# Row-statistic broadcast through DRAM, earlier norm statistics and RG-LRU gate-weight loads, and a folded LRU sum of squares

A Trainium2 kernel in Tile, reviewed for correctness before it was run.

## The reference

~~~python
import jax, jax.numpy as jnp
from jax import lax
import numpy as np
D_MODEL = 2048
BATCH = 1
SEQ = 512
DEPTH = 1
N_HEADS = 8
N_KV_HEADS = 2
HEAD_DIM = 128
ATTN_WIDTH = N_HEADS * HEAD_DIM
KV_WIDTH = N_KV_HEADS * HEAD_DIM
Q_BLOCK = 128
ROPE_THETA = 10000.0
ROPE_PAIRS = HEAD_DIM // 4
GRID_W = 64
LRU_WIDTH = D_MODEL // 2
LRU_BLOCKS = 8
LRU_BW = LRU_WIDTH // LRU_BLOCKS
LRU_C = 8.0
CONV_W = 4
CONV_PAD = (2, 1)
MIX_WIDTH = ATTN_WIDTH + LRU_WIDTH
IN_WIDTH = ATTN_WIDTH + 2 * KV_WIDTH + ATTN_WIDTH + 2 * LRU_WIDTH
SPLITS = (ATTN_WIDTH,
          ATTN_WIDTH + KV_WIDTH,
          ATTN_WIDTH + 2 * KV_WIDTH,
          2 * ATTN_WIDTH + 2 * KV_WIDTH,
          2 * ATTN_WIDTH + 2 * KV_WIDTH + LRU_WIDTH)
EPS = 1e-6
kernel_name = "hymba_griffin_axialrope_hybrid_block"
def rms_norm(x, w):
    xf = x.astype(jnp.float32)
    y = xf * lax.rsqrt(jnp.mean(xf * xf, axis=-1, keepdims=True) + EPS)
    return (y * w.astype(jnp.float32)).astype(x.dtype)
def axial_rope_tables(seq_len):
    rows = seq_len // GRID_W
    row = jnp.repeat(jnp.arange(rows, dtype=jnp.float32), GRID_W)
    col = jnp.tile(jnp.arange(GRID_W, dtype=jnp.float32), rows)
    inv_freq = ROPE_THETA ** (-jnp.arange(ROPE_PAIRS, dtype=jnp.float32) / ROPE_PAIRS)
    ang_r = row[:, None] * inv_freq[None, :]
    ang_c = col[:, None] * inv_freq[None, :]
    return jnp.cos(ang_r), jnp.sin(ang_r), jnp.cos(ang_c), jnp.sin(ang_c)
def rope_half(x, cos, sin):
    c = cos[None, :, None, :]
    s = sin[None, :, None, :]
    x1, x2 = jnp.split(x, 2, axis=-1)
    return jnp.concatenate([x1 * c - x2 * s, x2 * c + x1 * s], axis=-1)
def apply_axial_rope(x, tables):
    cr, sr, cc, sc = tables
    xf = x.astype(jnp.float32)
    x_row, x_col = jnp.split(xf, 2, axis=-1)
    out = jnp.concatenate([rope_half(x_row, cr, sr), rope_half(x_col, cc, sc)], axis=-1)
    return out.astype(x.dtype)
def attention_group(q, k, v, q_norm_w, k_norm_w):
    B, S, _ = q.shape
    G = N_HEADS // N_KV_HEADS
    tables = axial_rope_tables(S)
    q = rms_norm(q.reshape(B, S, N_HEADS, HEAD_DIM), q_norm_w)
    k = rms_norm(k.reshape(B, S, N_KV_HEADS, HEAD_DIM), k_norm_w)
    q = apply_axial_rope(q, tables)
    k = apply_axial_rope(k, tables)
    v = v.reshape(B, S, N_KV_HEADS, HEAD_DIM)
    scale = HEAD_DIM ** -0.5
    nb = S // Q_BLOCK
    q_blocks = q.reshape(B, nb, Q_BLOCK, N_KV_HEADS, G, HEAD_DIM).transpose(1, 0, 3, 4, 2, 5)
    k_t = k.transpose(0, 2, 1, 3)
    v_t = v.transpose(0, 2, 1, 3)
    def block(qb):
        s = jnp.einsum('bkgqd,bksd->bkgqs', qb.astype(jnp.float32), k_t.astype(jnp.float32)) * scale
        p = jax.nn.softmax(s, axis=-1)
        return jnp.einsum('bkgqs,bksd->bkgqd', p, v_t.astype(jnp.float32)).astype(q.dtype)
    out = lax.map(block, q_blocks)
    return out.transpose(1, 0, 4, 2, 3, 5).reshape(B, S, ATTN_WIDTH)
def block_diag(x, w):
    B, S, _ = x.shape
    xb = x.reshape(B, S, LRU_BLOCKS, LRU_BW)
    return jnp.einsum('bsnc,ncd->bsnd', xb, w).reshape(B, S, LRU_WIDTH)
def linear_scan(a, b, reverse):
    def op(c1, c2):
        a1, b1 = c1
        a2, b2 = c2
        return a1 * a2, a2 * b1 + b2
    _, h = lax.associative_scan(op, (a, b), axis=1, reverse=reverse)
    return h
def rg_lru_direction(xf, wa, ba, wx, bx, lam, reverse):
    r = jax.nn.sigmoid(block_diag(xf, wa) + ba)
    i = jax.nn.sigmoid(block_diag(xf, wx) + bx)
    log_a = -LRU_C * r * jax.nn.softplus(-lam)
    a = jnp.exp(log_a)
    mult = jnp.sqrt(-jnp.expm1(2.0 * log_a))
    return linear_scan(a, mult * (i * xf), reverse)
def lru_group(xr, conv_w, conv_b, lru_wa, lru_ba, lru_wx, lru_bx, lru_lambda):
    xc = lax.conv_general_dilated(xr, conv_w.astype(xr.dtype), window_strides=(1,),
                                  padding=[CONV_PAD],
                                  dimension_numbers=('NWC', 'WIO', 'NWC'),
                                  feature_group_count=LRU_WIDTH) + conv_b
    xf = xc.astype(jnp.float32)
    h_fwd = rg_lru_direction(xf, lru_wa[0].astype(jnp.float32), lru_ba[0].astype(jnp.float32),
                             lru_wx[0].astype(jnp.float32), lru_bx[0].astype(jnp.float32),
                             lru_lambda[0].astype(jnp.float32), reverse=False)
    h_bwd = rg_lru_direction(xf, lru_wa[1].astype(jnp.float32), lru_ba[1].astype(jnp.float32),
                             lru_wx[1].astype(jnp.float32), lru_bx[1].astype(jnp.float32),
                             lru_lambda[1].astype(jnp.float32), reverse=True)
    return (h_fwd + h_bwd).astype(xr.dtype)
def setup_inputs(seed: int = 0) -> dict:
    key = jax.random.key(seed)
    ks = jax.random.split(key, 16)
    f32 = jnp.float32
    x = jax.random.normal(ks[0], (BATCH, SEQ, D_MODEL), f32)
    norm_w = 1.0 + 0.02 * jax.random.normal(ks[1], (D_MODEL,), f32)
    w_in = jax.random.normal(ks[2], (D_MODEL, IN_WIDTH), f32) * D_MODEL ** -0.5
    q_norm_w = 1.0 + 0.02 * jax.random.normal(ks[3], (HEAD_DIM,), f32)
    k_norm_w = 1.0 + 0.02 * jax.random.normal(ks[4], (HEAD_DIM,), f32)
    conv_w = jax.random.normal(ks[5], (CONV_W, 1, LRU_WIDTH), f32) * CONV_W ** -0.5
    conv_b = 0.01 * jax.random.normal(ks[6], (LRU_WIDTH,), f32)
    lru_wa = jax.random.normal(ks[7], (2, LRU_BLOCKS, LRU_BW, LRU_BW), f32) * LRU_BW ** -0.5
    lru_ba = 0.01 * jax.random.normal(ks[8], (2, LRU_WIDTH), f32)
    lru_wx = jax.random.normal(ks[9], (2, LRU_BLOCKS, LRU_BW, LRU_BW), f32) * LRU_BW ** -0.5
    lru_bx = 0.01 * jax.random.normal(ks[10], (2, LRU_WIDTH), f32)
    u = jax.random.uniform(ks[11], (2, LRU_WIDTH), f32, minval=0.9, maxval=0.999)
    a0 = u ** (1.0 / LRU_C)
    lru_lambda = jnp.log(a0) - jnp.log1p(-a0)
    attn_norm_w = 1.0 + 0.02 * jax.random.normal(ks[12], (ATTN_WIDTH,), f32)
    lru_norm_w = 1.0 + 0.02 * jax.random.normal(ks[13], (LRU_WIDTH,), f32)
    w_out = jax.random.normal(ks[14], (MIX_WIDTH, D_MODEL), f32) * MIX_WIDTH ** -0.5
    return {"x": x, "norm_w": norm_w, "w_in": w_in, "q_norm_w": q_norm_w, "k_norm_w": k_norm_w,
            "conv_w": conv_w, "conv_b": conv_b, "lru_wa": lru_wa, "lru_ba": lru_ba,
            "lru_wx": lru_wx, "lru_bx": lru_bx, "lru_lambda": lru_lambda,
            "attn_norm_w": attn_norm_w, "lru_norm_w": lru_norm_w, "w_out": w_out}
def hybrid_layer(x, norm_w, w_in, q_norm_w, k_norm_w, conv_w, conv_b, lru_wa, lru_ba, lru_wx,
                 lru_bx, lru_lambda, attn_norm_w, lru_norm_w, w_out):
    h = rms_norm(x, norm_w)
    proj = jnp.einsum('bsd,de->bse', h, w_in)
    q, k, v, g_attn, xr, g_lru = jnp.split(proj, SPLITS, axis=-1)
    attn_out = attention_group(q, k, v, q_norm_w, k_norm_w)
    lru_out = lru_group(xr, conv_w, conv_b, lru_wa, lru_ba, lru_wx, lru_bx, lru_lambda)
    mixed = jnp.concatenate([rms_norm(attn_out, attn_norm_w) * jax.nn.silu(g_attn),
                             rms_norm(lru_out, lru_norm_w) * jax.nn.silu(g_lru)], axis=-1)
    return x + jnp.einsum('bse,ed->bsd', mixed, w_out)
def reference(x, norm_w, w_in, q_norm_w, k_norm_w, conv_w, conv_b, lru_wa, lru_ba, lru_wx,
              lru_bx, lru_lambda, attn_norm_w, lru_norm_w, w_out):
    for _ in range(DEPTH):
        x = hybrid_layer(x, norm_w, w_in, q_norm_w, k_norm_w, conv_w, conv_b, lru_wa, lru_ba,
                         lru_wx, lru_bx, lru_lambda, attn_norm_w, lru_norm_w, w_out)
    return x
_drawn_inputs = setup_inputs
def setup_inputs(seed=0):
    import zlib
    import numpy as np
    out = dict(_drawn_inputs(seed))
    spreads = {}
    factors = {'norm_w': 3.044,
     'q_norm_w': 7.885,
     'k_norm_w': 7.817,
     'lru_ba': 54.462,
     'lru_bx': 42.226,
     'attn_norm_w': 31.492,
     'lru_norm_w': 29.702,
     'conv_b': 3.218}
    for name, (base, spread) in spreads.items():
        noise = np.random.default_rng([zlib.crc32(name.encode()), seed]).standard_normal(out[name].shape)
        drawn = base * np.exp(spread * noise) if base else spread * noise
        out[name] = __import__('jax').numpy.asarray(drawn.astype(out[name].dtype))
    for name, factor in factors.items():
        out[name] = (out[name] * factor).astype(out[name].dtype)
    return out
~~~

## The kernel before

This version passed the check below.

~~~python
from contextlib import ExitStack
import numpy as np
import concourse.bass as bass
import concourse.tile as tile
from concourse import mybir
from concourse._compat import with_exitstack
from concourse.masks import make_identity
F32 = mybir.dt.float32
F32R = mybir.dt.float32r
AF = mybir.ActivationFunctionType
ALU = mybir.AluOpType
AX = mybir.AxisListType
P = 128
SEQ = 512
DM = 2048
KT = DM // P
NT = SEQ // P
HD = 128
NH = 8
NKV = 2
G = NH // NKV
NB = 8
EPS = 1e-6
GRID_W = 64
ROPE_PAIRS = HD // 4
ROPE_THETA = 10000.0
LRU_K2, LRU_B4 = 12, 9
ATT_K2, ATT_B4, ATT_PT = 9, 4, 2
AHEAD = 600
WARM, WARM2 = 13, 6
STEPS = 2
H = 256
C_Q, C_K, C_GA, C_XR, C_GL = 0, 1024, 1536, 2560, 3584
R_CW, R_CB, R_BA, R_BX, R_LAM, R_AN, R_LN, R_END = 0, 32, 40, 56, 72, 88, 96, 104
@with_exitstack
def hybrid_kernel(
    ctx: ExitStack,
    tc: tile.TileContext,
    x: bass.AP,
    norm_w: bass.AP,
    w_in: bass.AP,
    q_norm_w: bass.AP,
    k_norm_w: bass.AP,
    conv_w: bass.AP,
    conv_b: bass.AP,
    lru_wa: bass.AP,
    lru_ba: bass.AP,
    lru_wx: bass.AP,
    lru_bx: bass.AP,
    lru_lambda: bass.AP,
    attn_norm_w: bass.AP,
    lru_norm_w: bass.AP,
    w_out: bass.AP,
    rope: bass.AP,
    out: bass.AP,
):
    nc = tc.nc
    xf = x.rearrange("b s d -> (b s) d")
    of = out.rearrange("b s d -> (b s) d")
    pools, order = {}, {"left": [], "right": []}
    def opened(name, side):
        pools[name] = tc.alloc_tile_pool(name=name, bufs=1, side=side, reuse_waits="tile")
        order[side].append(name)
        return pools[name]
    def closed(*names):
        for name in names:
            for side in order.values():
                if side and side[-1] == name:
                    side.pop()
                    pools.pop(name).release()
    cp = opened("cp", "left")
    opened("wr", "left")
    opened("xw", "left")
    opened("end", "right").tile([P, 24], F32, tag="end", name="end")
    hring = opened("hq", "right").ring(8 * 2048, name="hring")
    aring = pools["hq"].ring(8 * 2048, name="aring")
    opened("lru", "right")
    ps = ctx.enter_context(tc.tile_pool(name="ps", bufs=4, space=bass.MemoryType.PSUM))
    dp = ctx.enter_context(tc.tile_pool(name="dp", bufs=1, space=bass.MemoryType.DRAM))
    cnt = [0]
    def nm(s):
        cnt[0] += 1
        return f"{s}_{cnt[0]}"
    def x2():
        return pools["xw"].tile([P, SEQ], F32R, tag="x2", bufs=32, name=nm("x2"))
    def work():
        return ("lru", LRU_K2, LRU_B4) if "lru" in pools else ("att", ATT_K2, ATT_B4)
    def k2(dt=F32, shape=(P, SEQ)):
        pool, n, _ = work()
        return pools[pool].tile(list(shape), dt, tag="k2", bufs=n, name=nm("k2"))
    def b4(dt=F32, shape=(P, 2, SEQ)):
        pool, _, n = work()
        return pools[pool].tile(list(shape), dt, tag="b4", bufs=n, name=nm("b4"))
    def ev():
        for pool, n in (("lru", 4), ("qkv", 8), ("fin", 4)):
            if pool in pools:
                return pools[pool].tile([P, SEQ], F32, tag="ev", bufs=n, name=nm("ev"))
    def pj():
        return ps.tile([P, SEQ], F32, tag="pj", name=nm("pj"))
    def mm():
        return ps.tile([P, SEQ], F32, tag="mm", name=nm("mm"))
    def const(shape, name, dt=F32):
        return cp.tile(list(shape), dt, tag=name, name=name)
    def f(ap):
        return ap.bitcast(F32)
    def mm3(acc, lh, ll, rh, rl, start, stop):
        nc.tensor.matmul(acc, lh, rh, start=start, stop=False)
        nc.tensor.matmul(acc, lh, rl, start=False, stop=False)
        nc.tensor.matmul(acc, ll, rh, start=False, stop=stop)
    ident = const([P, P], "ident")
    make_identity(nc, ident)
    ones = const([P, P], "ones")
    nc.gpsimd.memset(ones, 1.0)
    nhalf = const([P, 48], "nhalf")
    nc.gpsimd.memset(nhalf, -0.5)
    nw_st = const([KT, P], "nw_st")
    vec_st = const([R_END, P], "vec_st")
    def vec_load():
        for lo, src in (
            (R_CW, conv_w.rearrange("t o (n p) -> (t o n) p", p=P)),
            (R_CB, conv_b.rearrange("(n p) -> n p", p=P)),
            (R_BA, lru_ba.rearrange("d (n p) -> (d n) p", p=P)),
            (R_BX, lru_bx.rearrange("d (n p) -> (d n) p", p=P)),
            (R_LAM, lru_lambda.rearrange("d (n p) -> (d n) p", p=P)),
            (R_AN, attn_norm_w.rearrange("(n p) -> n p", p=P)),
            (R_LN, lru_norm_w.rearrange("(n p) -> n p", p=P)),
        ):
            nc.sync.dma_start(vec_st[lo : lo + src.shape[0], :], src)
    nw = const([P, KT], "nw")
    vec = const([P, R_END], "vec")
    def columns(dst, src):
        n = src.shape[0]
        pt = mm()
        nc.tensor.transpose(pt[:, :n], src, ident[:n, :n])
        with tc.high_priority():
            nc.vector.tensor_copy(dst, pt[:, :n])
    def v1(r):
        return vec[:, r : r + 1]
    def wraw(w, r0, c0, nk=1, queue=nc.sync):
        raw = pools["wr"].tile([P, 2, SEQ], F32, tag="wr", bufs=3, name=nm("wr"))
        src = w[r0 : r0 + 2 * P, c0 : c0 + SEQ].rearrange("(k p) e -> p k e", p=P)
        for k in range(nk):
            ks = slice(k * 2 // nk, (k + 1) * 2 // nk)
            queue.dma_start(raw[:, ks, :], src[:, ks, :])
            yield raw
    turn_of = [0]
    def wsplit(raw, k):
        turn_of[0] += k
        pool = pools["wx" if "wx" in pools and turn_of[0] % 2 else "xw"]
        hi = pool.tile([P, SEQ], F32R, tag="wh", bufs=4, name=nm("wh"))
        lo = pool.tile([P, SEQ], F32R, tag="wl", bufs=4, name=nm("wl"))
        nc.scalar.copy(hi, raw[:, k, :])
        nc.vector.tensor_sub(lo, raw[:, k, :], f(hi))
        return hi, lo
    def wload(w, r0, c0):
        with tc.high_priority(AHEAD):
            (raw,) = wraw(w, r0, c0)
            return [wsplit(raw, k) for k in range(2)]
    xh, xl = [None] * KT, [None] * KT
    ssq = const([P, NT, KT // 2], "ssq")
    def xload(c, nk=1):
        xc = b4(shape=(P, NT, 2 * P))
        for k in range(nk):
            ks = slice(k * 2 * P // nk, (k + 1) * 2 * P // nk)
            cs = slice(c * 2 * P + ks.start, c * 2 * P + ks.stop)
            nc.sync.dma_start(xc[:, :, ks], xf[:, cs].rearrange("(t p) d -> p t d", p=P))
            yield xc
    def xturn(xc, kk):
        pt = mm()
        for t in range(NT):
            ks = slice(kk % 2 * P, (kk % 2 + 1) * P)
            nc.tensor.transpose(pt[:, t * P : (t + 1) * P], xc[:, t, ks], ident)
        xh[kk], xl[kk] = x2(), x2()
        nc.scalar.activation(xh[kk], pt, AF.Identity, scale=nw[:, kk : kk + 1])
        nc.vector.scalar_tensor_tensor(
            xl[kk], pt, nw[:, kk : kk + 1], f(xh[kk]), op0=ALU.mult, op1=ALU.subtract
        )
    def xsquare(xc, c):
        for t in range(NT):
            nc.vector.scalar_tensor_tensor(
                xc[:, t, :], xc[:, t, :], 1.0, xc[:, t, :], op0=ALU.mult, op1=ALU.mult,
                accum_out=ssq[:, t, c : c + 1],
            )
    def xchunk(c):
        with tc.high_priority(AHEAD):
            (xc,) = xload(c)
        yield
        with tc.high_priority(AHEAD):
            for k in range(2):
                xturn(xc, 2 * c + k)
        xsquare(xc, c)
        yield
    def rsqrt_mean(dst, src, n, width):
        nc.gpsimd.tensor_scalar(dst, src, 1.0 / n, EPS, op0=ALU.mult, op1=ALU.add)
        nc.gpsimd.tensor_tensor(dst, dst, nhalf[:, :width], op=ALU.pow)
    rstd = const([P, NT], "rstd")
    rbc = const([P, SEQ], "rbc")
    def rows(dst, col, dg):
        for t in range(NT):
            nc.vector.tensor_scalar(dg[:, t, :], ident, col[:, t : t + 1], None, op0=ALU.mult)
        pb = mm()
        nc.tensor.matmul(pb, ones, dg.rearrange("p t q -> p (t q)"), start=True, stop=True)
        nc.vector.tensor_copy(dst, pb)
    def xstats():
        s = const([P, NT], "xsum")
        nc.vector.reduce_sum(s, ssq, axis=AX.X)
        rsqrt_mean(rstd, s, DM, NT)
        rows(rbc, rstd, k2(shape=(P, NT, P)))
    def proj_feat(c0, acc, first=None, given={}):
        acc += [pj() for _ in range(4)]
        for c in range(KT // 2):
            if c == 0 and first:
                for k, (wh, wl) in enumerate(first):
                    for j, (w, x_) in enumerate(((wh, xh), (wl, xh), (wh, xl))):
                        for e in range(4):
                            nc.tensor.matmul(
                                acc[e], w[:, e * P : (e + 1) * P], x_[k],
                                start=k == 0 and j == 0, stop=False,
                            )
                            if (j, e) in ((1, 1), (2, 3)):
                                yield c, 2 * k + j - 1
                        if (k, j) == (0, 0):
                            yield None
                continue
            ws = given[c] if c in given else wload(w_in, c * 2 * P, c0)
            for e in range(4):
                es = slice(e * P, (e + 1) * P)
                for k, (wh, wl) in enumerate(ws):
                    kk = 2 * c + k
                    mm3(acc[e], wh[:, es], wl[:, es], xh[kk], xl[kk], kk == 0, kk == KT - 1)
                yield c, e
    def tok_block(acc, w, r0, c0, lh, ll, nk):
        acc += [pj() for _ in range(NT)]
        for c in range(nk // 2):
            ws = wload(w, r0 + c * 2 * P, c0)
            for t in range(NT):
                ts_ = slice(t * P, (t + 1) * P)
                for k, (wh, wl) in enumerate(ws):
                    kk = 2 * c + k
                    mm3(acc[t], lh[kk][:, ts_], ll[kk][:, ts_], wh, wl, kk == 0, kk == nk - 1)
                yield c, t
    def proj_tok(c0, acc):
        yield from tok_block(acc, w_in, 0, c0, xh, xl, KT)
    def weave(fill, chain):
        for n in chain:
            for _ in range(n):
                next(fill, None)
    def drain(fill):
        for _ in fill:
            pass
    c1 = const([P, 2 * NB], "c1")
    c2 = const([P, 2 * NB], "c2")
    def lru_consts():
        lam = vec[:, R_LAM : R_LAM + 2 * NB]
        w = 2 * NB
        a, y, s, s2, acc = (const([P, w], f"lc{j}") for j in range(5))
        nc.vector.tensor_scalar(a, lam, -1.0, None, op0=ALU.mult)
        nc.vector.tensor_tensor(a, a, lam, op=ALU.max)
        nc.scalar.activation(y, a, AF.Exp, scale=-1.0)
        nc.vector.tensor_scalar(s, y, 2.0, None, op0=ALU.add)
        nc.vector.reciprocal(s, s)
        nc.vector.tensor_mul(s, s, y)
        nc.vector.tensor_mul(s2, s, s)
        nc.vector.tensor_scalar(acc, s2, 1.0 / 17, 1.0 / 15, op0=ALU.mult, op1=ALU.add)
        for j in (13, 11, 9, 7, 5, 3, 1):
            nc.vector.tensor_mul(acc, acc, s2)
            nc.vector.tensor_scalar(acc, acc, 1.0 / j, None, op0=ALU.add)
        nc.vector.tensor_mul(acc, acc, s)
        nc.vector.tensor_scalar(a, lam, -1.0, 0.0, op0=ALU.mult, op1=ALU.max)
        nc.vector.scalar_tensor_tensor(a, acc, 2.0, a, op0=ALU.mult, op1=ALU.add)
        nc.vector.tensor_scalar(c1, a, -8.0, None, op0=ALU.mult)
        nc.vector.tensor_scalar(c2, a, -4.0, None, op0=ALU.mult)
    hp, ap_ = [None] * (NB // 2), [None] * (NH // 2)
    sums = {}
    def evac_bc(acc):
        res = []
        with tc.high_priority():
            for a in acc:
                e = ev()
                nc.vector.tensor_mul(e, a, rbc)
                res.append(e)
        return res
    def lru_half(half, acc):
        grs = []
        for n in range(4 * half, 4 * half + 4):
            gr = k2(shape=(P, 4, P))
            with tc.high_priority(AHEAD):
                nc.sync.dma_start(gr[:, 0:2, :], lru_wa[:, n].rearrange("d c e -> c d e"))
                nc.sync.dma_start(gr[:, 2:4, :], lru_wx[:, n].rearrange("d c e -> c d e"))
            grs.append(gr)
        xrs = evac_bc(acc)
        for b in range(0, 4, 2):
            bs = slice(b, b + 2)
            steps = ((6, 4, 8, 4), (10, 5, 8, 5))[half][bs]
            yield from lru_pair(4 * half + b, xrs[bs], grs[bs], steps, 99 if half and b else 0)
    def lru_pair(n0, xrs, grs, steps, rest):
        xcs, cs, rs, is_, ths = [], [], [], [], []
        for n, xr, gr in zip((n0, n0 + 1), xrs, grs):
            with tc.high_priority(AHEAD // 2):
                gh, gl = k2(F32R, (P, 4, P)), k2(F32R, (P, 4, P))
                nc.scalar.copy(gh, gr)
                nc.vector.tensor_sub(gl, gr, f(gh))
                xc = k2()
                xcs.append(xc)
                nc.scalar.activation(
                    xc, xr, AF.Identity, bias=v1(R_CB + n), scale=v1(R_CW + 2 * NB + n)
                )
                for j, o in ((0, -2), (1, -1), (3, 1)):
                    d0, d1 = max(0, -o), SEQ - max(0, o)
                    nc.vector.scalar_tensor_tensor(
                        xc[:, d0:d1], xr[:, d0 + o : d1 + o], v1(R_CW + j * NB + n),
                        xc[:, d0:d1], op0=ALU.mult, op1=ALU.add,
                    )
                ch, cl = k2(F32R), k2(F32R)
                nc.scalar.copy(ch, xc)
                nc.vector.tensor_sub(cl, xc, f(ch))
                cs.append((gh, gl, ch, cl))
        for b, n in enumerate((n0, n0 + 1)):
            yield steps[b]
            gh, gl, ch, cl = cs[b]
            rs.append(b4())
            is_.append(b4())
            for dst, j0, bias in ((rs[b], 0, R_BA), (is_[b], 2, R_BX)):
                for d in range(2):
                    pg = mm()
                    mm3(pg, gh[:, j0 + d, :], gl[:, j0 + d, :], ch, cl, True, True)
                    nc.scalar.activation(
                        dst[:, d, :], pg, AF.Sigmoid, bias=v1(bias + d * NB + n)
                    )
            i = is_[b]
            nc.vector.tensor_mul(i, i, xcs[b][:, None, :].broadcast_to([P, 2, SEQ]))
        yield rest
        for b, n in enumerate((n0, n0 + 1)):
            ths.append(b4())
            for d in range(2):
                j = d * NB + n
                nc.scalar.activation(
                    ths[b][:, d, :], rs[b][:, d, :], AF.Tanh, scale=c2[:, j : j + 1]
                )
        for b, n in enumerate((n0, n0 + 1)):
            for d in range(2):
                j, r = d * NB + n, rs[b][:, d, :]
                last = nc.scalar.activation(r, r, AF.Exp, scale=c1[:, j : j + 1])
        with tc.issue_after(last.ins):
            for t in ths:
                nc.scalar.activation(t, t, AF.Sqrt, scale=-1.0)
        for b, n in enumerate((n0, n0 + 1)):
            a, i, t = rs[b], is_[b], ths[b]
            nc.vector.scalar_tensor_tensor(t, a, 1.0, t, op0=ALU.add, op1=ALU.mult)
            nc.vector.tensor_mul(i, i, t)
            for d in range(2):
                s = slice(None, None, -1 if d else 1)
                nc.vector.tensor_tensor_scan(
                    i[:, d, s], a[:, d, s], i[:, d, s], 0.0, ALU.mult, ALU.add
                )
            if b == 0:
                hp[n // 2] = hring.tile([P, 2, SEQ], F32, name=nm("hs"))
            nc.vector.tensor_add(hp[n // 2][:, b, :], i[:, 0, :], i[:, 1, :])
    def lru_squares():
        hsum = pools["rot"].tile([P, 2, SEQ], F32, tag="hsum", name="hsum")
        nc.scalar.activation(hsum, hp[0], AF.Square)
        for pair in hp[1:]:
            yield 2
            sq = pools["rot"].tile([P, 2, SEQ], F32, tag="hsq", bufs=1, name=nm("hsq"))
            nc.scalar.activation(sq, pair, AF.Square)
            nc.vector.tensor_add(hsum, hsum, sq)
        sums["l"] = [hsum[:, k, :] for k in range(2)]
    def rope_consts():
        rq, rk = (pools["rope"].tile([P, NT, 2, HD], F32, name=n, tag=n) for n in ("rq", "rk"))
        for dst, src, sc in ((rk, k_norm_w, 1.0), (rq, q_norm_w, HD**-0.5)):
            nc.sync.dma_start(dst, rope.rearrange("(t p) c d -> p t c d", p=P))
            wb = k2(shape=(P, 2, HD))
            nc.sync.dma_start(wb[:, 0, :], src[None, :].broadcast_to([P, HD]))
            if sc != 1.0:
                nc.vector.tensor_scalar(wb[:, 0, :], wb[:, 0, :], sc, None, op0=ALU.mult)
            nc.vector.tensor_copy(
                wb[:, 1, :].rearrange("p (a s d) -> p a s d", s=2, d=32),
                wb[:, 0, :].rearrange("p (a s d) -> p a s d", s=2, d=32)[:, :, ::-1, :],
            )
            for t in range(NT):
                nc.vector.tensor_mul(dst[:, t], dst[:, t], wb)
        return rq, rk
    def evac_tok(acc, tile_of):
        res = []
        with tc.high_priority():
            for t in range(NT):
                e = tile_of()
                nc.scalar.activation(e, acc[t], AF.Identity, scale=rstd[:, t : t + 1])
                res.append(e)
        return res
    def norm_rope(es, nh, tab):
        es = [e[:, : nh * HD].rearrange("p (h d) -> p h d", d=HD) for e in es]
        rs = []
        for e in es:
            r = pools["rot"].tile([P, nh], F32, tag=f"rr{nh}", bufs=NT, name=nm("rr"))
            for h in range(nh):
                sq = pools["rot"].tile([P, HD], F32, tag="sh", bufs=1, name=nm("sh"))
                nc.scalar.activation(sq, e[:, h, :], AF.Square, accum_out=r[:, h : h + 1])
            rsqrt_mean(r, r, HD, nh)
            rs.append(r)
        for t, (e, r) in enumerate(zip(es, rs)):
            sq = pools["rot"].tile([P, nh, HD], F32, tag="sq", bufs=2, name=nm("sq"))
            nc.vector.tensor_mul(e, e, r[:, :, None].broadcast_to([P, nh, HD]))
            for s in range(2):
                nc.vector.tensor_mul(
                    sq.rearrange("p h (a s d) -> p h a s d", s=2, d=32)[:, :, :, s, :],
                    e.rearrange("p h (a s d) -> p h a s d", s=2, d=32)[:, :, :, 1 - s, :],
                    tab[:, t, 1, :].rearrange("p (a s d) -> p a s d", s=2, d=32)[:, None, :, s, :]
                    .broadcast_to([P, nh, 2, 32]),
                )
            nc.vector.tensor_mul(e, e, tab[:, t, 0, :][:, None, :].broadcast_to([P, nh, HD]))
            nc.vector.tensor_add(e, e, sq)
        return es
    kth, ktl = [None] * NKV, [None] * NKV
    vh = [None] * NT
    vl = [None] * NT
    def turn(rot, h):
        pt = mm()
        for t in range(NT):
            nc.tensor.transpose(pt[:, t * P : (t + 1) * P], rot[t][:, h, :], ident)
        return pt
    def split_ps(pt, hi, lo):
        nc.scalar.copy(hi, pt)
        nc.vector.tensor_sub(lo, pt, f(hi))
    def kv(es):
        rot = norm_rope(es, NKV, rk)
        yield 20
        opened("wx", "right")
        for t in range(NT):
            vv = es[t][:, NKV * HD :]
            vt = pools["qkv"].tile([P, 2, NKV * HD], F32R, tag="v", bufs=NT, name=nm("v"))
            vh[t], vl[t] = vt[:, 0, :], vt[:, 1, :]
            nc.scalar.copy(vh[t], vv)
            nc.vector.tensor_sub(vl[t], vv, f(vh[t]))
        yield from lru_squares()
        for h in range(NKV):
            yield (16, 4)[h]
            kt = pools["qkv"].tile([P, 2, SEQ], F32R, tag="kt", bufs=NKV, name=nm("kt"))
            kth[h], ktl[h] = kt[:, 0, :], kt[:, 1, :]
            split_ps(turn(rot, h), kth[h], ktl[h])
        r = group_rstd(sums["l"], "r_l", NB * P)
        yield 4
        rows(gbc, r, pools["rope"].tile([P, NT, P], F32, tag="kv", bufs=NT, name=nm("kv")))
    def turned(rot, h):
        q = b4(F32R)
        split_ps(turn(rot, h), q[:, 0, :], q[:, 1, :])
        return q[:, 0, :], q[:, 1, :]
    def weights(q, g, t):
        qh, ql = q
        tt = slice(t * P, (t + 1) * P)
        sc = mm()
        mm3(sc, qh[:, tt], ql[:, tt], kth[g], ktl[g], True, True)
        mx = pools["att"].tile([P, 1], F32, tag="mx", bufs=6, name=nm("mx"))
        nc.vector.tensor_reduce(mx, sc, axis=AX.X, op=ALU.max, negate=True)
        p = k2()
        sm = pools["att"].tile([P, 1], F32, tag="sm", bufs=6, name=nm("sm"))
        nc.scalar.activation(p, sc, AF.Exp, bias=mx, accum_out=sm)
        nc.vector.reciprocal(sm, sm)
        nc.gpsimd.tensor_scalar(p, p, sm, 0.0, op0=ALU.mult, op1=ALU.add)
        return p
    def turn_weights(p, t, pth, ptl):
        tt = slice(t * P, (t + 1) * P)
        pt = mm()
        for s in range(NT):
            nc.tensor.transpose(pt[:, s * P : (s + 1) * P], p[:, s * P : (s + 1) * P], ident)
        p3 = pt.rearrange("p (s q) -> p s q", q=P)
        nc.scalar.copy(pth[:, :, tt], p3)
        nc.vector.tensor_sub(ptl[:, :, tt], p3, f(pth[:, :, tt]))
    def values(h, pth, ptl):
        gs = slice(h // G * HD, (h // G + 1) * HD)
        o = mm()
        for s in range(NT):
            mm3(o, vh[s][:, gs], vl[s][:, gs], pth[:, s, :], ptl[:, s, :], s == 0, s == NT - 1)
        if h % 2 == 0:
            ap_[h // 2] = aring.tile([P, 2, SEQ], F32, name=nm("av"))
        av, asum = ap_[h // 2][:, h % 2, :], sums["a"]
        nc.vector.tensor_copy(av, o)
        if h == 0:
            nc.scalar.activation(asum, av, AF.Square)
        else:
            sq = k2()
            nc.scalar.activation(sq, av, AF.Square)
            nc.gpsimd.tensor_add(asum, asum, sq)
    def attention(rots):
        qs, ps_, pts = {h: turned(rots[0], h) for h in range(2)}, {}, {}
        yield 13
        last = NH * NT
        for i in range(last + 3):
            h, t = divmod(i, NT)
            if i < last:
                ps_[i] = weights(qs[h], h // G, t)
                if t == 0 and h + 2 < NH:
                    qs[h + 2] = turned(rots[(h + 2) // G], (h + 2) % G)
            j = i - 3
            if j >= 0 and j % NT == NT - 1:
                values(j // NT, *pts.pop(j // NT))
            j = i - 2
            if 0 <= j < last:
                h, t = divmod(j, NT)
                if t == 0:
                    pts[h] = [
                        pools["att"].tile([P, NT, SEQ], F32R, tag="pt", bufs=ATT_PT, name=nm("pt"))
                        for _ in range(2)
                    ]
                turn_weights(ps_.pop(j), t, *pts[h])
            yield STEPS
    def gate(gs, pairs, row, sig):
        for e, g in enumerate(gs):
            if e == 0 or sig is not k2:
                ss = [sig() for _ in gs] if sig is k2 else [sig()]
                for s, src in zip(ss, gs if sig is k2 else [g]):
                    nc.scalar.activation(s, src, AF.Sigmoid)
            s = ss[e] if sig is k2 else ss[0]
            yield 4
            dst = pairs[e // 2][:, e % 2, :]
            nc.vector.scalar_tensor_tensor(g, g, v1(row + e), s, op0=ALU.mult, op1=ALU.mult)
            nc.vector.tensor_mul(dst, dst, g)
    def fin_s(shape=(P, SEQ)):
        return pools["fin"].tile(list(shape), F32, tag="s", bufs=2, name=nm("s"))
    def group_rstd(src, name, n):
        pr = mm()
        for t in range(NT):
            for k, part in enumerate(src):
                nc.tensor.matmul(
                    pr[:, t : t + 1], part[:, t * P : (t + 1) * P], ones[:, 0:1],
                    start=k == 0, stop=k == len(src) - 1,
                )
        r = const([P, NT], name)
        nc.vector.tensor_copy(r, pr[:, :NT])
        rsqrt_mean(r, r, n, NT)
        return r
    gbc = const([P, SEQ], "gbc")
    def normed(pair):
        nc.vector.tensor_mul(pair, pair, gbc[:, None, :].broadcast_to([P, 2, SEQ]))
    P1, Q6, Q5, Q7, P2, Q3, Q4 = (0, 0), (5, 5), (4, 3), (3, 4), (2, 2), (6, 1), (1, 6)
    def halves(t):
        return t.rearrange("p k (j e) -> p (k j) e", e=H)
    def combine(src, op):
        res = pools["fin"].tile([P, 4, H], F32, tag="t4", bufs=2, name=nm("t4"))
        a = nc.vector.tensor_tensor
        if op == ALU.add:
            a(res[:, 0:2], src[:, 1:3], src[:, 0:1].broadcast_to([P, 2, H]), op=op)
            a(res[:, 2], res[:, 0], src[:, 2], op=op)
            a(res[:, 3], res[:, 2], src[:, 3], op=op)
        else:
            a(res[:, 0:2], src[:, 0:1].broadcast_to([P, 2, H]), src[:, 1:3], op=op)
            a(res[:, 2], src[:, 1], res[:, 1], op=op)
            a(res[:, 3], src[:, 3], res[:, 2], op=op)
        return res
    def seven(src, op, hi, lo):
        src = halves(src)
        res = combine(src, op)
        for to, part in ((slice(0, 3), src[:, 1:4]), (slice(3, 7), res)):
            nc.scalar.copy(hi[:, to], part)
            nc.vector.tensor_sub(lo[:, to], part, f(hi[:, to]))
    def kept(pool, n=7):
        return [pool.tile([P, n, H], F32R, tag=t, bufs=1, name=t) for t in (nm("mh"), nm("ml"))]
    mixed = [[(NH + 2 * q) * P, None] for q in range(4)] + [[2 * q * P, None] for q in range(4)]
    NW, WF = 7, 3
    wn = [0]
    def operand(src):
        i = wn[0] % NW
        wn[0] += 1
        pool = pools["fin" if i < WF else "out"]
        hi, lo = (
            pool.tile([P, SEQ], F32R, tag=f"{t}{i}", bufs=1, name=nm(t)) for t in ("oh", "ol")
        )
        nc.scalar.copy(hi, src)
        nc.vector.tensor_sub(lo, src, f(hi))
        return hi, lo
    def load(src):
        tag, n = ("rw", 10) if "out" in pools else ("wr", 3)
        pool = pools["out" if "out" in pools else "wr"]
        raw = pool.tile([P, SEQ], F32, tag=tag, bufs=n, name=nm(tag))
        nc.sync.dma_start(raw, src)
        return raw
    def blk(i, k, j):
        r0 = mixed[i][0] + k * P
        return w_out[r0 : r0 + P, j * SEQ : (j + 1) * SEQ]
    TA, TB, TC, TD = range(4)
    tsum = [
        [dp.tile([P, 2, SEQ], F32, tag=f"ts{c}{k}", bufs=1, name=nm("ts")) for k in range(4)]
        for c in range(4)
    ]
    def sums_in_dram():
        def two(c, k, j):
            r0 = mixed[2 * c][0]
            w = w_out[r0 : r0 + 4 * P, j * SEQ : (j + 1) * SEQ]
            return w.rearrange("(n k p) e -> p k n e", k=2, p=P)[:, k]
        def put(c, t, src):
            nc.gpsimd.dma_start(tsum[c][t], src)
        def add(c, t, src):
            nc.gpsimd.dma_start(tsum[c][t], src, accum_op=ALU.add)
        for c0 in (0, 2):
            cs = (c0, c0 + 1)
            for c in cs:
                yield put(c, TA, two(c, 0, 1))
                yield put(c, TB, two(c, 1, 0))
            for c in cs:
                yield add(c, TA, two(c, 0, 0))
                yield add(c, TB, two(c, 0, 0))
            for c in cs:
                yield put(c, TC, tsum[c][TA])
            for c in cs:
                yield add(c, TC, two(c, 1, 0))
            for c in cs:
                yield put(c, TD, tsum[c][TC])
            for c in cs:
                yield add(c, TD, two(c, 1, 1))
    def out_loads(g, second, i):
        add = nc.vector.tensor_add
        if g == 0:
            t = [tsum[i // 2][k][:, i % 2, :] for k in range(4)]
            for src in (
                (blk(i, 1, 1), blk(i, 1, 0), t[TD]) if second else (blk(i, 0, 1), t[TC], t[TA], t[TB])
            ):
                yield load(src)
        elif not second:
            b12, b11, b21 = load(blk(i, 0, 3)), load(blk(i, 0, 2)), load(blk(i, 1, 2))
            yield b12
            add(b12, b12, b11)
            kept_c[i] = aring.tile([P, SEQ], F32, name=nm("tc"))
            add(kept_c[i], b12, b21)
            add(b11, b11, b21)
            yield kept_c[i]
            yield b12
            yield b11
        else:
            b22, b21 = load(blk(i, 1, 3)), load(blk(i, 1, 2))
            yield b22
            add(kept_c[i], kept_c[i], b22)
            yield b21
            yield kept_c[i]
    kept_c = {}
    PASS = (((0, "P1"), (5, "Q6"), (4, "Q5"), (3, "Q7")), ((2, "P2"), (6, "Q3"), (1, "Q4")))
    TAIL = 2
    def uses():
        for g in range(2):
            for second in range(2):
                ops = len(PASS[second])
                for i in range(8 - TAIL):
                    for k in range(ops):
                        yield g, second, k, i
                for k in range(ops):
                    for i in range(8 - TAIL, 8):
                        yield g, second, k, i
    order_ = list(uses())
    ready, src_of, todo_ = {}, {}, [0]
    def prepare(upto):
        while todo_[0] < min(upto, len(order_)):
            g, second, k, i = use = order_[todo_[0]]
            todo_[0] += 1
            if (g, second, i) not in src_of:
                src_of[g, second, i] = out_loads(g, second, i)
            ready[use] = operand(next(src_of[g, second, i]))
    def residual(g):
        for t in range(NT):
            nc.sync.dma_start(xts[g][t], xf[t * P : (t + 1) * P, 2 * g * SEQ : 2 * (g + 1) * SEQ])
    def residual_tiles():
        return [
            pools["out"].tile([P, 2 * SEQ], F32, tag="xt", bufs=NT, name=nm("xt")) for _ in range(NT)
        ]
    def store(g, t, j, part=slice(0, SEQ), queue=None):
        cs = slice(j * SEQ + part.start, j * SEQ + part.stop)
        os_ = slice(2 * g * SEQ + cs.start, 2 * g * SEQ + cs.stop)
        (queue or nc.gpsimd).dma_start(of[t * P : (t + 1) * P, os_], xts[g][t][:, cs])
    xts = {}
    def outputs(work):
        bank, tmp, at = {}, {}, [0]
        def take(key):
            bank[key] = pj() if at[0] % 8 >= 4 else mm()
            at[0] += 1
            return bank[key]
        def tm(tag, s):
            tmp[tag, s] = fin_ev()
            return tmp[tag, s]
        def fin_ev():
            return pools["fin"].tile([P, SEQ], F32, tag="ev", bufs=4, name=nm("ev"))
        def done(g, name, s):
            xt = xts[g]
            b00, b01 = xt[s][:, :SEQ], xt[s][:, SEQ:]
            b10, b11 = xt[2 + s][:, :SEQ], xt[2 + s][:, SEQ:]
            v = nc.vector
            if name == "P1":
                nc.scalar.copy(tm("a", s), bank[name, s])
                v.tensor_add(b11, b11, tmp["a", s])
            elif name == "Q6":
                v.tensor_sub(tm("b", s), bank[name, s], tmp["a", s])
                v.tensor_sub(b01, b01, tmp["b", s])
            elif name == "Q5":
                v.tensor_add(tm("c", s), bank[name, s], tmp["b", s])
                v.tensor_add(b00, b00, tmp["c", s])
            elif name == "Q7":
                v.tensor_add(b00, bank[name, s], b00)
                store(g, s, 0)
                v.tensor_sub(b01, b01, bank[name, s])
                v.tensor_add(b10, b10, tmp["c", s])
            elif name == "P2":
                v.tensor_add(b11, bank[name, s], b11)
                store(g, 2 + s, 1)
            elif name == "Q3":
                v.tensor_add(b10, bank[name, s], b10)
                store(g, 2 + s, 0, queue=nc.sync if g else None)
            elif g == 0 or s == 0:
                v.tensor_add(b01, bank[name, s], b01)
                store(g, s, 1, queue=nc.sync if g else None)
            else:
                for h in range(2):
                    hs = slice(h * H, (h + 1) * H)
                    v.tensor_add(b01[:, hs], bank[name, s][:, hs], b01[:, hs])
                    store(g, s, 1, hs, nc.sync)
        def mult(use, s):
            g, second, k, i = use
            a, name = PASS[second][k]
            ah, al = mixed[i][1]
            bh, bl = ready[use]
            ts_ = slice(s * P, (s + 1) * P)
            if i == 0:
                take((name, s))
            for j, (lh, rh) in enumerate(((ah, bh), (ah, bl), (al, bh))):
                nc.tensor.matmul(
                    bank[name, s], lh[:, a, ts_], rh, start=i == 0 and j == 0,
                    stop=i == 7 and j == 2,
                )
            if i == 7:
                done(g, name, s)
        for n, use in enumerate(order_):
            g, second, k, i = use
            prepare(n + NW - 1)
            if (second, k, i) == (0, 0, 3):
                xts.setdefault(g, None)
                xts[g] = xts[g] or residual_tiles()
                residual(g)
            if g == 0 and not second and k == 0:
                next(work, None)
            if i < 8 - TAIL:
                for s in range(2):
                    mult(use, s)
            elif i == 7:
                for s in range(2):
                    for m in range(8 - TAIL, 8):
                        mult((g, second, k, m), s)
    ctx.enter_context(tc.manual_schedule(engines={mybir.EngineType.PE}))
    a1, a2, a3, a4, a5 = [], [], [], [], []
    warm, wv = mm(), ones.bitcast(mybir.dt.bfloat16)
    def busy(n):
        for _ in range(n):
            nc.tensor.matmul(warm[:, : 2 * P], wv[:, :P], wv, start=True, stop=True)
    opened("rope", "left")
    busy(WARM)
    s1 = ExitStack()
    s1.enter_context(tc.manual_schedule(engines={mybir.EngineType.SP}))
    s2 = ExitStack()
    s2.enter_context(
        tc.manual_schedule(engines={mybir.EngineType.Activation, mybir.EngineType.DVE})
    )
    given = {}
    with tc.high_priority():
        xs, ws = xload(0, 2), wraw(w_in, 0, C_XR, 2, nc.scalar)
        xc, raw = next(xs), next(ws)
        nc.scalar.dma_start(nw_st, norm_w.rearrange("(k p) -> k p", p=P))
        next(xs), next(ws)
        table = const([P, 1], "table")
        nc.scalar.activation(table, ones[:, :1], AF.Exp)
        columns(nw, nw_st)
        first = [wsplit(raw, 0)]
        xturn(xc, 0)
        busy(WARM2)
    chunks = [xchunk(c) for c in range(1, KT // 2)]
    loads, turns = iter(chunks), iter(chunks)
    for step in proj_feat(C_XR, a1, first, given):
        if step is None:
            with tc.high_priority():
                first.append(wsplit(raw, 1))
                xturn(xc, 1)
            xsquare(xc, 0)
            next(next(loads), None)
            given[1] = wload(w_in, 2 * P, C_XR)
            continue
        c, e = step
        if (e == 0 or e == 2) and c:
            next(next(loads, iter(())), None)
        if (e, c) == (2, 0) or (e == 1 and c) or (e, c) in ((3, 1), (3, 2)):
            next(next(turns, iter(())), None)
        if (c, e) == (1, 2):
            given[2] = wload(w_in, 4 * P, C_XR)
            s2.close()
        if (c, e) == (2, 3):
            vec_load()
        if (c, e) == (5, 3):
            columns(vec, vec_st)
        if (c, e) == (KT // 2 - 1, 0):
            with tc.high_priority():
                xstats()
    s1.close()
    lru_consts()
    jobs = sums_in_dram()
    fill = proj_feat(C_XR + SEQ, a2)
    weave(fill, lru_half(0, a1))
    drain(fill)
    rq, rk = rope_consts()
    kvs = []
    def kv_proj():
        yield from proj_tok(C_K, a3)
        kvs.extend(
            evac_tok(
                a3, lambda: pools["rope"].tile([P, SEQ], F32, tag="kv", bufs=NT, name=nm("kv"))
            )
        )
    weave(kv_proj(), lru_half(1, a2))
    closed("lru")
    opened("rot", "left")
    opened("qkv", "right")
    rots = []
    def q_proj(c0, acc):
        yield from proj_tok(c0, acc)
        rots.append(norm_rope(evac_tok(acc, ev), G, rq))
    def both():
        yield from q_proj(C_Q, a4)
        yield from q_proj(C_Q + SEQ, a5)
    fill = both()
    weave(fill, kv(kvs))
    drain(fill)
    closed("rot", "rope", "wx")
    sums["a"] = pools["qkv"].tile([P, SEQ], F32, tag="asum", name="asum")
    opened("att", "right")
    late = []
    def gates():
        todo = iter(())
        for n, (c0, row) in enumerate(((C_GL, R_LN), (C_GL + SEQ, R_LN + 4), (C_GA, R_AN))):
            acc, wait = [], 0
            for k, _ in enumerate(proj_feat(c0, acc)):
                if 32 * n + k >= 16 and k % 2 == 0:
                    next(jobs, None)
                if n == 0 and k >= 16 and k % 4 == 0:
                    normed(hp[k // 4 - 4])
                if wait == 0:
                    wait = next(todo, 99)
                wait -= 1
                yield
            if n < 2:
                todo = gate(evac_bc(acc), hp[2 * n : 2 * n + 2], row, k2)
            else:
                late.extend(evac_bc(acc))
    fill = gates()
    with tc.manual_schedule(engines={mybir.EngineType.Pool}):
        weave(fill, attention(rots))
        for _ in range(6):
            next(fill)
    r = group_rstd([sums["a"]], "r_a", NH * HD)
    closed("att", "qkv")
    opened("fin", "right")
    for _ in range(3):
        next(fill)
    rows(gbc, r, fin_s((P, NT, P)))
    def build(i, pair, where):
        mixed[i][1] = hi, lo = where(7)
        seven(pair, ALU.subtract, hi, lo)
    for q in range(4):
        for _ in range(2):
            next(fill, None)
        build(q, hp[q], lambda n: kept(pools["fin"]))
    drain(fill)
    def later():
        for pair in ap_[:2]:
            normed(pair)
        yield 6
        todo = gate(late, ap_[:2], R_AN, fin_s)
        for _ in range(3):
            yield next(todo)
        build(4, ap_[0], lambda n: [hring.tile([P, n, H], F32R, name=nm(t)) for t in ("mh", "ml")])
        yield from todo
        for pair in ap_[2:]:
            normed(pair)
    acc = []
    fill = proj_feat(C_GA + SEQ, acc)
    weave(fill, later())
    drain(fill)
    gs = evac_bc(acc)
    with tc.high_priority(AHEAD):
        prepare(2)
    closed("xw", "wr")
    opened("out", "left")
    xts[0] = residual_tiles()
    last_mixed = [kept(pools["out"]) for _ in range(3)]
    with tc.high_priority(AHEAD):
        prepare(NW - 1)
    def last_gates():
        yield
        build(5, ap_[1], lambda n: last_mixed[0])
        yield
        todo = gate(gs, ap_[2:], R_AN + 4, fin_s)
        for _ in range(3):
            next(todo)
        yield
        build(6, ap_[2], lambda n: last_mixed[1])
        drain(todo)
        yield
        build(7, ap_[3], lambda n: last_mixed[2])
        yield
    with tc.manual_schedule(
        engines={mybir.EngineType.Activation, mybir.EngineType.DVE, mybir.EngineType.SP}
    ):
        outputs(last_gates())
    closed("out", "cp")
    closed("fin", "hq", "end")
def _rope_table():
    s = np.arange(SEQ)
    row = (s // GRID_W).astype(np.float32)
    col = (s % GRID_W).astype(np.float32)
    ex = -np.arange(ROPE_PAIRS, dtype=np.float32) / np.float32(ROPE_PAIRS)
    inv = np.power(np.float32(ROPE_THETA), ex).astype(np.float32)
    ar, ac = row[:, None] * inv[None, :], col[:, None] * inv[None, :]
    cos = [np.cos(ar), np.cos(ar), np.cos(ac), np.cos(ac)]
    sin = [-np.sin(ar), np.sin(ar), -np.sin(ac), np.sin(ac)]
    return np.stack([np.concatenate(cos, 1), np.concatenate(sin, 1)], 1).astype(np.float32)
_INS = [
    "x", "norm_w", "w_in", "q_norm_w", "k_norm_w", "conv_w", "conv_b", "lru_wa", "lru_ba",
    "lru_wx", "lru_bx", "lru_lambda", "attn_norm_w", "lru_norm_w", "w_out",
]
def kernel(**inputs):
    import concourse.bacc as _bacc
    from concourse.bass_utils import run_bass_kernel_spmd as _run
    nc = _bacc.Bacc("TRN2", target_bir_lowering=False, num_devices=1, dynamic_dma_scratch_size=1024)
    arrays, args = {}, []
    given = [(name, np.ascontiguousarray(inputs[name])) for name in _INS]
    for name, a in given + [("rope", _rope_table())]:
        arrays[f"in_{name}_dram"] = a
        args.append(
            nc.dram_tensor(
                f"in_{name}_dram", a.shape, mybir.dt.from_np(a.dtype), kind="ExternalInput"
            ).ap()
        )
    args.append(nc.dram_tensor("out_0_dram", (1, SEQ, DM), F32, kind="ExternalOutput").ap())
    with tile.TileContext(nc) as tc:
        hybrid_kernel(tc, *args)
    r = _run(nc, [arrays], core_ids=[0])
    return r.results[0]["out_0_dram"]
~~~

## The change

The change replaces the diagonal-times-ones fp32 matmul in `rows` with a small transpose, a 2 KiB trip through a DRAM tile and a broadcasting DMA, which takes a wide fp32 matmul and four vector instructions off the busy engines. `xstats` becomes a two-step generator that runs one weight chunk earlier, so that `rbc` is ready when the first projection is evacuated. The gate weights of the first RG-LRU half are loaded in the same window. The two halves of the LRU sum of squares are added on VectorE, so that `group_rstd` needs one matmul per token block instead of two.

~~~diff
--- before.py
+++ after.py
@@ -1,4 +1,5 @@
+import itertools
 from contextlib import ExitStack
 import numpy as np
 import concourse.bass as bass
 import concourse.tile as tile
@@ -194,19 +195,22 @@
         nc.gpsimd.tensor_scalar(dst, src, 1.0 / n, EPS, op0=ALU.mult, op1=ALU.add)
         nc.gpsimd.tensor_tensor(dst, dst, nhalf[:, :width], op=ALU.pow)
     rstd = const([P, NT], "rstd")
     rbc = const([P, SEQ], "rbc")
-    def rows(dst, col, dg):
-        for t in range(NT):
-            nc.vector.tensor_scalar(dg[:, t, :], ident, col[:, t : t + 1], None, op0=ALU.mult)
-        pb = mm()
-        nc.tensor.matmul(pb, ones, dg.rearrange("p t q -> p (t q)"), start=True, stop=True)
-        nc.vector.tensor_copy(dst, pb)
+    line_sb = const([NT, P], "line_sb")
+    def rows(dst, col):
+        pt = mm()
+        nc.tensor.transpose(pt[:NT, :P], col, ident)
+        nc.vector.tensor_copy(line_sb, pt[:NT, :P])
+        line = dp.tile([1, SEQ], F32, tag=nm("line"), bufs=1, name=nm("line"))
+        nc.gpsimd.dma_start(line.rearrange("o (t p) -> (o t) p", p=P), line_sb)
+        nc.gpsimd.dma_start(dst, line.broadcast_to([P, SEQ]))
     def xstats():
         s = const([P, NT], "xsum")
         nc.vector.reduce_sum(s, ssq, axis=AX.X)
         rsqrt_mean(rstd, s, DM, NT)
-        rows(rbc, rstd, k2(shape=(P, NT, P)))
+        yield
+        rows(rbc, rstd)
     def proj_feat(c0, acc, first=None, given={}):
         acc += [pj() for _ in range(4)]
         for c in range(KT // 2):
             if c == 0 and first:
@@ -279,16 +283,18 @@
                 e = ev()
                 nc.vector.tensor_mul(e, a, rbc)
                 res.append(e)
         return res
-    def lru_half(half, acc):
-        grs = []
+    gate_maps = {}
+    def gate_loads(half):
         for n in range(4 * half, 4 * half + 4):
             gr = k2(shape=(P, 4, P))
             with tc.high_priority(AHEAD):
                 nc.sync.dma_start(gr[:, 0:2, :], lru_wa[:, n].rearrange("d c e -> c d e"))
                 nc.sync.dma_start(gr[:, 2:4, :], lru_wx[:, n].rearrange("d c e -> c d e"))
-            grs.append(gr)
+            yield gr
+    def lru_half(half, acc):
+        grs = gate_maps.pop(half, None) or list(gate_loads(half))
         xrs = evac_bc(acc)
         for b in range(0, 4, 2):
             bs = slice(b, b + 2)
             steps = ((6, 4, 8, 4), (10, 5, 8, 5))[half][bs]
@@ -363,9 +369,10 @@
             yield 2
             sq = pools["rot"].tile([P, 2, SEQ], F32, tag="hsq", bufs=1, name=nm("hsq"))
             nc.scalar.activation(sq, pair, AF.Square)
             nc.vector.tensor_add(hsum, hsum, sq)
-        sums["l"] = [hsum[:, k, :] for k in range(2)]
+        nc.vector.tensor_add(hsum[:, 0, :], hsum[:, 0, :], hsum[:, 1, :])
+        sums["l"] = [hsum[:, 0, :]]
     def rope_consts():
         rq, rk = (pools["rope"].tile([P, NT, 2, HD], F32, name=n, tag=n) for n in ("rq", "rk"))
         for dst, src, sc in ((rk, k_norm_w, 1.0), (rq, q_norm_w, HD**-0.5)):
             nc.sync.dma_start(dst, rope.rearrange("(t p) c d -> p t c d", p=P))
@@ -439,9 +446,9 @@
             kth[h], ktl[h] = kt[:, 0, :], kt[:, 1, :]
             split_ps(turn(rot, h), kth[h], ktl[h])
         r = group_rstd(sums["l"], "r_l", NB * P)
         yield 4
-        rows(gbc, r, pools["rope"].tile([P, NT, P], F32, tag="kv", bufs=NT, name=nm("kv")))
+        rows(gbc, r)
     def turned(rot, h):
         q = b4(F32R)
         split_ps(turn(rot, h), q[:, 0, :], q[:, 1, :])
         return q[:, 0, :], q[:, 1, :]
@@ -766,8 +773,9 @@
         first = [wsplit(raw, 0)]
         xturn(xc, 0)
         busy(WARM2)
     chunks = [xchunk(c) for c in range(1, KT // 2)]
+    stats, maps = xstats(), gate_loads(0)
     loads, turns = iter(chunks), iter(chunks)
     for step in proj_feat(C_XR, a1, first, given):
         if step is None:
             with tc.high_priority():
@@ -788,11 +796,12 @@
         if (c, e) == (2, 3):
             vec_load()
         if (c, e) == (5, 3):
             columns(vec, vec_st)
-        if (c, e) == (KT // 2 - 1, 0):
+        if c == KT // 2 - 2 and e in (0, 1):
             with tc.high_priority():
-                xstats()
+                next(stats, None)
+            gate_maps.setdefault(0, []).extend(itertools.islice(maps, 2))
     s1.close()
     lru_consts()
     jobs = sums_in_dram()
     fill = proj_feat(C_XR + SEQ, a2)
@@ -851,9 +860,9 @@
     closed("att", "qkv")
     opened("fin", "right")
     for _ in range(3):
         next(fill)
-    rows(gbc, r, fin_s((P, NT, P)))
+    rows(gbc, r)
     def build(i, pair, where):
         mixed[i][1] = hi, lo = where(7)
         seven(pair, ALU.subtract, hi, lo)
     for q in range(4):
~~~

## The check

The check is the build for the chip, then a run in the instruction-level simulator with its race detector on. The run must end, and the outputs must be finite and agree with the reference within bounds. The ways it can end:

A. it passes
B. a data race: two accesses to the same memory (SBUF, PSUM or DRAM) that nothing orders, a PSUM bank conflict among them
C. a semaphore race: a wait that different increments can meet, or an increment or clear that is not ordered with a wait and can change what the wait sees
D. deadlock or hang: instructions wait on each other for ever, whether the build finds the cycle, the simulator stops, or the run times out
E. NaN or inf turns up in an output or on the way
F. wrong values: finite, but they differ from the reference by more than the check allows
G. a read of memory that was never written or still holds another tile's data, or an access out of bounds
H. the build refuses the kernel: no space, an operand or instruction that the hardware rules do not allow, or a check of the builder such as low-precision accumulation
I. the chip stops the program with an error

## The review, before the run

**Are the statistics complete when they are read?** `xstats` now starts at step (6,0).
- `xsquare` for chunk 0 runs at the `None` step.
- The `turns` iterator squares chunk 1 at (0,2), 2 at (1,1), 3 at (1,3), 4 at (2,1), 5 at (2,3), 6 at (3,1) and 7 at (4,1).
- All eight columns of `ssq` are therefore written in code before `nc.vector.reduce_sum(s, ssq, ...)`, and Tile orders the read after them.
- The second `next(stats, None)` at (6,1) runs `rows(rbc, rstd)`, and `evac_bc` reads `rbc` only later.

**`rows`, shapes.** `nc.tensor.transpose(pt[:NT, :P], col, ident)` takes [128,4] to [4,128] with a 128×128 identity. This is the convention `columns` uses with `ident[:n, :n]`. The copy reads exactly the 4×128 words that were written. `"o (t p) -> (o t) p"` puts token t·128+p at that offset, so the line is in token order, as the old `dg` layout was.

**`rows`, ordering.** The chain is PE, DVE into `line_sb`, a GpSimd DMA into `line`, and a GpSimd DMA into `dst`. Sharing a queue does not order the two DMAs. `line` is a Tile DRAM tile, though, so the read waits on the write's semaphore. `tsum` already relies on this with `put(c, TC, tsum[c][TA])`. Each call has its own tag through `nm("line")`. `line_sb` is single-buffered across three calls, and its write-after-read is tracked.

**`gbc` written twice.** The first contents are read by `normed(hp[...])` at n = 0, k = 16, 20, 24 and 28 of `gates`. The second `rows(gbc, r)` is traced after more than 80 fill steps. `normed(ap_...)` comes after that call.

**SWDGE load.** The broadcast is 128 runs of 2 KiB, the same as a `store`, and smaller than a `tsum` put of 256 runs. The scratch of 1024 already carries those.

**Gate loads.** `itertools.islice(maps, 2)` at (6,0) and (6,1) gives n = 0,1 and then 2,3. `gate_maps.pop(0)` therefore holds four tiles, and half 1 falls back to `list(gate_loads(1))`. The yield lies outside `high_priority`.
- `k2` slots: 4 maps plus 10 tiles of the first pair make 14 against 12. Tiles 13 and 14 take the slots of the first two maps, whose last readers (the `gl` subtractions) come earlier. The order is the old one minus the removed diagonal tile.
- SP is in code order here. The map loads need no used slot, so the chunk 7 load behind them cannot be trapped.

**PE order.** The transpose waits on the GpSimd `pow`, which depends only on earlier PE work. The four `mm` banks rotate as before, one per `rows` call. `rows` runs outside the Pool manual block.

**LRU sum.** `hsum[:, 0, :]` is added in place after the last pair. With one entry in `src`, `start` and `stop` are both true on each column. The mathematics is unchanged apart from rounding order.

**Numerics.** The fp32 transpose and the copies carry the value unchanged. The removed diagonal product gave the same number.

**Least trusted place: SBUF space.** `line_sb` adds 512 bytes per partition to `cp`, which lives to the end. The tightest phase is the last one.
- `cp` about 8064 (with `line_sb`)
- `out` 96256
- `fin` 90112
- the two rings 32768
- `end` 96

The sum is about 227296 bytes. The Trainium skill's SBUF page gives 224 KiB active per partition. Less the 1024 bytes of scratch requested here, that leaves 228352, so about 1 KiB remains. The phase with `xw`, `wr` and `fin` comes to about 225250. The `lru` and `att` phases are lower, near 221200 and 221600. It fits unless the builder reserves another kilobyte.

A smaller doubt is `line.broadcast_to([P, SEQ])` on a DRAM tile. The same zero-step read is already used on the `k_norm_w` and `q_norm_w` APs. Tiles here already take AP methods such as `rearrange` and `bitcast`.

Chances: A 87%, B 2%, C 1%, D 2%, E 1%, F 2%, G 1%, H 4%, I 0%.

Forecast: A.

## The result

The version passed the check. It also gave the right result on a Trainium2 chip.

## Why

The build, the simulator run with its race detector, and one run on a Trainium2 chip all came out right. No run with a part left out is shown, so each reason below comes from reading the code. Every counterfactual is not run.

**The DRAM round trip.** In `rows`, `nc.gpsimd.dma_start(line.rearrange("o (t p) -> (o t) p", p=P), line_sb)` writes the line, and `nc.gpsimd.dma_start(dst, line.broadcast_to([P, SEQ]))` reads it. The Trainium skill page "DMA: Bandwidth & Descriptors" states that sharing a queue does not order such a pair and that the completion semaphore must be waited for. Here `line` is a tile of the pool `dp`, so the dependency is tracked. `put(c, TC, tsum[c][TA])` after the `add` into that tile already relied on this in the version before. A DRAM buffer outside this tracking would have left the read unordered against the write.

**Layout.** The transpose takes `col`, [128, 4], to `pt[:NT, :P]`, with value (t, p) at row t and column p. The write then places it at t·128 + p, which is token order. The view `"o (p t) -> ..."` would have interleaved the blocks. The copy reads only the 4×128 words that the transpose wrote.

**Statistics one chunk earlier.** `reduce_sum` over `ssq` is now traced at step (6, 0). Chunk 0 is squared at the `None` step. The `turns` iterator squares chunks 1 to 7 at (0,2), (1,1), (1,3), (2,1), (2,3), (3,1) and (4,1). All eight columns are thus written earlier in code. Had the trigger been placed before (4, 1), column 7 would have been read unwritten.

**The generator.** `xstats` has one `yield`. The second `next(stats, None)`, at (6, 1), runs `rows(rbc, rstd)` to its end, and the default absorbs the end of the generator. The transpose stands in fixed PE order, but it waits only on work traced before it.

**Gate maps and slots.** `itertools.islice(maps, 2)` at two steps yields the four tiles of half 0. They are the first `k2` tiles, because the diagonal tile is gone, so their loads on SP wait for no slot. In the first pair, `gh`, `gl`, `xc`, `ch` and `cl` for two blocks make ten more tiles, 14 against 12 slots. The last two, `ch` and `cl` of the second block, need the slots of the first two maps. The last readers of those maps are the `nc.vector.tensor_sub(gl, gr, f(gh))` lines, which stand earlier in code.

**Buffers written again.** `line_sb` serves three calls through one buffer, and its reuse is tracked. `gbc` is read by `normed(hp[...])` at fill steps 16 to 28 of `gates`. The second write is traced after 83 fill steps woven into attention, then 6, then 3. Swapping these would have given the LRU rows the attention scale.

**LRU sum.** The two halves are added in place before `sums["l"]` names only `hsum[:, 0, :]`. Keeping both entries after the fold would have counted the second half twice.

**Space.** By the review's count about 227,296 of 228,352 bytes are used in the last phase. The build accepted the layout. The exact margin, the distance to the error bounds and the gain in time are not shown.

## On a chip

The check's race detector covers DRAM, so a write and a read of `line` that nothing orders can end in B; sharing a queue would not order them (the DMA skill page). Here the chip run was also right, which agrees with the tracked wait inferred from the code; one run does not try every timing.

## The review in hindsight

The forecast A was right. The deciding step was the ordering of the round trip: "Sharing a queue does not order the two DMAs. `line` is a Tile DRAM tile, though, so the read waits on the write's semaphore", backed by the `tsum` precedent. The chunk-by-chunk list of `xsquare` steps closed the other serious doubt, an early read of `ssq`, and the count of 14 tiles against 12 slots closed the deadlock.

SBUF space was named the least trusted place, and the sum left about 1 KiB; the build accepted it. Two sentences are looser than the rest. "The removed diagonal product gave the same number" was stated without support, though nothing depended on exact equality. The phrase "the chunk 7 load behind them" should say the weight load of chunk 7, because the `x` load of chunk 7 is issued at (3, 2), well before the maps.

## What to carry to other kernels

When a broadcast is moved from a matmul to a write and read through DRAM, check that the buffer is one whose dependencies are tracked, because a shared DMA queue does not order the read after the write. When a reduction is moved earlier, list the step at which each of its inputs is written and compare the last one with the new place. When loads are hoisted, count the tiles of their tag up to the first reuse of a slot, and check that the readers that free the slot stand earlier in code.
